# A change to a kernel

A Trainium2 kernel in raw Bass. Each change is traced through the code before it is run; then its result is given, and at the end why.

## The inputs

From the reference program:

~~~python
D_MODEL = 1024
BATCH = 1
SEQ = 256
DEPTH = 1
N_MIXERS = 2
RMS_EPS = 1e-5
SSD_EXPAND = 2
SSD_D_INNER = SSD_EXPAND * D_MODEL
SSD_HEADDIM = 64
SSD_N_HEADS = SSD_D_INNER // SSD_HEADDIM
SSD_N_GROUPS = 4
SSD_HEADS_PER_GROUP = SSD_N_HEADS // SSD_N_GROUPS
SSD_D_STATE = 128
SSD_D_CONV = 4
SSD_CHUNK = 128
SSD_GN = SSD_N_GROUPS * SSD_D_STATE
SSD_CONV_DIM = SSD_D_INNER + 2 * SSD_GN
SSD_IN_DIM = SSD_D_INNER + SSD_CONV_DIM + SSD_N_HEADS
DA_HEAD_DIM = 64
DA_N_HEADS = D_MODEL // (2 * DA_HEAD_DIM)
DA_Q_BLOCK = 128
MEM_LEN = 256
XA_N_HEADS = 4
XA_HEAD_DIM = D_MODEL // XA_N_HEADS
N_EXPERTS = 32
TOP_K = 4
D_FF = D_MODEL
SWIGLU_LIMIT = 7.0
SWIGLU_ALPHA = 1.702
MOE_BLOCK = 256
N_SSD_LAYERS = (DEPTH + N_MIXERS - 1) // N_MIXERS
N_DA_LAYERS = DEPTH // N_MIXERS
kernel_name = 'hybrid_ssd_diffattn_memxattn_moe'
~~~

The reference program's inputs, by name, type and shape:

~~~text
x: float32 [1, 256, 1024]
mem: float32 [1, 256, 1024]
mixer_norm: float32 [1, 1024]
xattn_norm: float32 [1, 1024]
mem_norm: float32 [1, 1024]
ffn_norm: float32 [1, 1024]
ssd_w_in: float32 [1, 1024, 5152]
ssd_conv_w: float32 [1, 4, 3072]
ssd_conv_b: float32 [1, 3072]
ssd_dt_bias: float32 [1, 32]
ssd_a_log: float32 [1, 32]
ssd_d: float32 [1, 32]
ssd_norm: float32 [1, 2048]
ssd_w_out: float32 [1, 2048, 1024]
da_w_qkv: float32 [0, 1024, 3072]
da_lambda_q1: float32 [0, 64]
da_lambda_k1: float32 [0, 64]
da_lambda_q2: float32 [0, 64]
da_lambda_k2: float32 [0, 64]
da_subln: float32 [0, 128]
da_w_o: float32 [0, 1024, 1024]
xa_w_q: float32 [1, 1024, 1024]
xa_w_kv: float32 [1, 1024, 2048]
xa_w_o: float32 [1, 1024, 1024]
moe_w_router: float32 [1, 1024, 32]
moe_b_router: float32 [1, 32]
moe_w_gate_up: float32 [1, 32, 1024, 2048]
moe_b_gate_up: float32 [1, 32, 2048]
moe_w_down: float32 [1, 32, 1024, 1024]
moe_b_down: float32 [1, 32, 1024]
final_norm: float32 [1024]
~~~

## The kernel

This version passes the check below. Parts that the changes do not touch are left out, as marked.

~~~python
from contextlib import ExitStack
import concourse.bass as bass
from concourse import mybir
F32 = mybir.dt.float32
F32R = mybir.dt.float32r
I32 = mybir.dt.int32
U32 = mybir.dt.uint32
ALU = mybir.AluOpType
ACT = mybir.ActivationFunctionType
AX_X = mybir.AxisListType.X
ds = bass.ds
P = 128
SEQ = 256
TC = SEQ // P
D = 1024
KD = D // P
DI = 2048
HEADS, HD, GROUPS, HPG = 32, 64, 4, 8
GW_ = DI // GROUPS
NCONV = 3072 // P
XH, XHD = 4, 256
NE, TOPK = 32, 4
SLOTS = 64
CHUNKS = SEQ // SLOTS
NCOL = NE * CHUNKS
DUMMY = NCOL
PAIRS = NE // 2
MAX_EXTRA = TOPK * SEQ // (SLOTS + 1)
EXTRA_PAIRS = (MAX_EXTRA + 1) // 2
EPS = 1e-5
LIMIT, ALPHA = 7.0, 1.702
WP = 4096
EP = 2048
EPIECES = 12
RSLOTS = 8
HSLOTS = 4
def build(nc, x, mem, mixer_norm, xattn_norm, mem_norm, ffn_norm, w_in, conv_w, conv_b, dt_bias, a_log,
          d_skip, ssd_norm, w_out, xa_w_q, xa_w_kv, xa_w_o, w_router, b_router, w_gate_up, b_gate_up,
          w_down, b_down, final_norm, out):
    with ExitStack() as ctx:
        def sb(name, shape, dt=F32):
            return ctx.enter_context(nc.sbuf_tensor(name, shape, dt))
        def sem(name):
            return ctx.enter_context(nc.semaphore(name))
        def big(name, floats):
            start = -(-nc.sbuf_base // 32) * 32
            return sb(name, [P, floats]), start
        ring, ring_at = big("ring", (RSLOTS + HSLOTS) * EP)
        wring, wring_at = big("wring", 3 * WP)
        mid, mid_at = big("mid", HSLOTS * EP)
        h = sb("h", [P, TC, D])
        sq, sq_at = big("sq", 2048)
        def part(base, first, end, r=None, **sizes):
            v = base[:, first:end]
            return v.rearrange(r, **sizes) if r else v
        lo_ring = nc.alloc_sbuf_tensor_at("lo_ring", [P, HSLOTS * EP], F32R, offset=ring_at + 4 * RSLOTS * EP)
        hi_ring = nc.alloc_sbuf_tensor_at("hi_ring", [P, HSLOTS * EP], F32R, offset=mid_at)
        wlo = nc.alloc_sbuf_tensor_at("wlo", [P, 3 * WP], F32R, offset=wring_at)
        act_lo = nc.alloc_sbuf_tensor_at("act_lo", [P, 6144], F32R, offset=ring_at)
        uth = nc.alloc_sbuf_tensor_at("uth", [P, 4096], F32R, offset=ring_at + 4 * 12288)
        sq_lo = nc.alloc_sbuf_tensor_at("sq_lo", [P, 2048], F32R, offset=sq_at)
        xT = part(mid, 0, 2048, r="p (k s) -> p k s", k=KD)
        memT = part(mid, 2048, 4096, r="p (k s) -> p k s", k=KD)
        kT = part(mid, 4096, 6144, r="p (k s) -> p k s", k=KD)
        vb = part(mid, 6144, 8192, r="p (t n) -> p t n", t=TC)
        zs = part(ring, 0, 4096, r="p (t n) -> p t n", t=TC)
        yb = part(ring, 4096, 8192, r="p (t n) -> p t n", t=TC)
        xd = part(ring, 8192, 12288, r="p (t n) -> p t n", t=TC)
        uTh = part(uth, 0, 4096, r="p (k s) -> p k s", k=16)
        uTl = part(act_lo, 0, 4096, r="p (k s) -> p k s", k=16)
        x3 = "p (k s) -> p k s"
        xz = part(hi_ring, 4096, 6144, r=x3, k=KD), part(sq_lo, 0, 2048, r=x3, k=KD)
        xq = part(hi_ring, 0, 2048, r=x3, k=KD), part(act_lo, 4096, 6144, r=x3, k=KD)
        xo = part(hi_ring, 0, 2048, r=x3, k=KD), part(hi_ring, 2048, 4096, r=x3, k=KD)
        uT = part(ring, 12288, 16384, r="p (k s) -> p k s", k=16)
        bcT = part(ring, 16384, 18432, r="p (k s) -> p k s", k=8)
        cv = part(ring, 18432, 20480, r="p (b m s) -> p b m s", b=4, m=2)
        btok = part(ring, 18432, 18944, r="p (g n) -> p g n", g=GROUPS)
        xde = part(ring, 18944, 19456)
        ytmp = part(ring, 19456, 19968)
        cbm = part(ring, 19968, 20224, r="p (b l) -> p b l", b=2)
        mt = part(ring, 20480, 22528, r="p (b h l) -> p b h l", b=2, h=HPG)
        du = part(ring, 22528, 24576, r="p (b h l) -> p b h l", b=2, h=HPG)
        rows_a = part(ring, 20480, 20608)
        rows_b = part(ring, 20608, 20736)
        bg_rows = part(sq, 0, 512, r="p (n f) -> p n f", n=4)
        xn0 = part(ring, 4096, 6144, r="p (t n) -> p t n", t=TC)
        states = part(sq, 0, 2048, r="p (g n) -> p g n", g=GROUPS)
        xn2 = part(sq, 0, 2048, r="p (t n) -> p t n", t=TC)
        qT = part(sq, 0, 2048, r="p (k s) -> p k s", k=KD)
        g_ffn = part(sq, 0, D)
        mask4 = part(sq, D, D + 2 * NCOL, r="p (t c) -> p t c", t=TC)
        pr = part(ring, 6144, 8192, r="p (t h m) -> p t h m", t=TC, h=XH)
        prT = part(mid, 4096, 6144, r="p (h c s) -> p h c s", h=XH, c=2)
        wslot = [part(wring, WP * s, WP * (s + 1)) for s in range(3)]
        at = [3072]
        def late(n, r=None, **kw):
            v = wring[:, at[0]:at[0] + n]
            at[0] += n
            return v.rearrange(r, **kw) if r else v
        g_fin = late(D)
        xn = late(2048, "p (t n) -> p t n", t=TC)
# ... lines 103 to 151 left out
        ps = [ctx.enter_context(nc.psum_tensor(f"ps{b}", [P, 512], F32)) for b in range(8)]
        (ld_x, ld_mem, ld_rows, ld_small, ld_bg, ld_g, ld_bdn, ld_wdt, ld_wrt, cst_step, cst_done) = (
            sem(n) for n in ("ld_x", "ld_mem", "ld_rows", "ld_small", "ld_bg", "ld_g", "ld_bdn", "ld_wdt",
                             "ld_wrt", "cst_step", "cst_done"))
        w_ready = [sem(f"w_ready{s}") for s in range(3)]
        e_ready = [sem(f"e_ready{s}") for s in range(RSLOTS)]
        (e_used, par_ps, par_sb, std, normed, nt_ps, nt_dve, nt_act, dt_ps, dt_e, dt_s, da_ok, ac_ps,
         u_ps, conv_done, silu_done, z_ps, z_done, xs_ps, xs_done, bt_ps, bt_sb, dec_in, dec_ok) = (
            sem(n) for n in ("e_used", "par_ps", "par_sb", "std", "normed", "nt_ps", "nt_dve",
                             "nt_act", "dt_ps", "dt_e", "dt_s", "da_ok", "ac_ps", "u_ps", "conv_done",
                             "silu_done", "z_ps", "z_done", "xs_ps", "xs_done", "bt_ps", "bt_sb", "dec_in",
                             "dec_ok"))
        (du_ok, prep_ps, diff_ok, cb_ok, exp_ok, mt_ok, main_ps, st_ok, xde_ok, y_read, u_ok, ssu_ok, kv_ps,
         kv_sb, stdu, un_ok, ut_ps, ut_hi, ut_lo, wo_ps, h_ok) = (
            sem(n) for n in ("du_ok", "prep_ps", "diff_ok", "cb_ok", "exp_ok", "mt_ok", "main_ps", "st_ok",
                             "xde_ok", "y_read", "u_ok", "ssu_ok", "kv_ps", "kv_sb", "stdu", "un_ok", "ut_ps",
                             "ut_hi", "ut_lo", "wo_ps", "h_ok"))
        (q_ps, q_sb, sc_ps, nmax, pexp, pn_ok, pT_ps, pT_sb, pv_ps, pv_sb) = (
            sem(n) for n in ("q_ps", "q_sb", "sc_ps", "nmax", "pexp", "pn_ok", "pT_ps", "pT_sb", "pv_ps",
                             "pv_sb"))
        (rt_ps, lmax, rexp, mask_ok, gate_ok, rank_ps, cnt_ps, val_ok, pos_ps, pick_ok, lst_ps, lst_ok) = (
            sem(n) for n in ("rt_ps", "lmax", "rexp", "mask_ok", "gate_ok", "rank_ps", "cnt_ps", "val_ok",
                             "pos_ps", "pick_ok", "lst_ps", "lst_ok"))
        stack_ok, fadd, ld_gf, wh_ok, wl_ok, xz_hi, xz_lo, oh_ok = (
            sem(n) for n in ("stack_ok", "fadd", "ld_gf", "wh_ok", "wl_ok", "xz_hi", "xz_lo", "oh_ok"))
        (hi_ok, lo_ok, hot_ok, gathered, xh_ok, xs_ok, gv_ok, t_ps, gu_free, gb_ok, sg_ok, av_ok, sc_ok, st_ps,
         sT_ok, y_ok, fin_ps, fsum, stdf, o_ok, ld_out) = (
            sem(n) for n in ("hi_ok", "lo_ok", "hot_ok", "gathered", "xh_ok", "xs_ok", "gv_ok", "t_ps",
                             "gu_free", "gb_ok", "sg_ok", "av_ok", "sc_ok", "st_ps", "sT_ok", "y_ok", "fin_ps", "fsum", "stdf", "o_ok", "ld_out"))
        def cols(w, row0, c0):
            return w[row0:row0 + D, c0:c0 + 512].rearrange("(k p) n -> p k n", p=P)
        pieces = [cols(w_in, 0, DI + DI), cols(w_in, 0, DI + DI + 512)]
        pieces += [cols(w_in, 0, DI + 512 * n) for n in range(4)]
        pieces += [cols(w_in, 0, 512 * n) for n in range(4)]
        pieces += [cols(xa_w_kv, 0, 512 * n) for n in range(3)]
        pieces += [cols(w_out, D * k, 512 * n) for k in range(2) for n in range(2)]
        pieces += [cols(xa_w_kv, 0, 512 * 3)]
        pieces += [cols(xa_w_q, 0, 512 * n) for n in range(2)]
        pieces += [cols(xa_w_o, 0, 512 * n) for n in range(2)]
        W_U, W_Z, W_OUT, W_Q, W_O = 0, 6, 13, 18, 20
        KV_PIECE = (10, 11, 12, 17)
        KV_BANK = (0, 1, 0, 1, 0, 1, 0, 7)
        KV_FILL = (2, 1, 1, 1, 1, 1, 1, 1)
        def used(n):
            if n < W_Z:
                return u_ps, 2 * (n - W_U) + 2
            if n < KV_PIECE[0]:
                return z_ps, 2 * (n - W_Z) + 2
            if n in KV_PIECE:
                return kv_ps, 2 * KV_PIECE.index(n) + 2
            if n < W_Q:
                return wo_ps, (1, 2, 5, 6)[n - W_OUT]
            return (q_ps, 2 * (n - W_Q) + 2) if n < W_O else (wo_ps, 9 + n - W_O)
        SPLIT = (6, 7, 8, 9, 13, 14, 15, 16, 18, 19, 20, 21)
        even, odd = ((lo_ring, 2), (lo_ring, 3)), ((lo_ring, 1), (hi_ring, 0))
        late_ = ((lo_ring, 0), (lo_ring, 1)), ((lo_ring, 2), (lo_ring, 3))
        HI_AT = (even, odd, even, odd) + 4 * late_
        HI_FREE = ((), (), ((z_ps, 1), (z_ps, 2)), ((z_ps, 3), (z_ps, 4)), (), (),
                   ((wo_ps, 1),) * 2, ((wo_ps, 2),) * 2, ((wo_ps, 5),) * 2, ((wo_ps, 6),) * 2,
                   ((q_ps, 2),) * 2, ((q_ps, 4),) * 2)
        def w_parts(n, k):
            base, slot = HI_AT[SPLIT.index(n)][k // 4]
            c0 = EP * slot + 512 * (k % 4)
            return base[:, c0:c0 + 512], wlo[:, WP * (n % 3) + 512 * k:WP * (n % 3) + 512 * (k + 1)]
        def w_half(n, half):
            base, slot = HI_AT[SPLIT.index(n)][half]
            c0 = WP * (n % 3) + EP * half
            return wring[:, c0:c0 + EP], base[:, EP * slot:EP * (slot + 1)], wlo[:, c0:c0 + EP]
        def wpiece(n):
            return wslot[n % 3].rearrange("p (k n) -> p k n", k=KD)
        gu_dram = w_gate_up.rearrange("e (k p) (a g n) -> e g a p k n", p=P, a=2, g=2)
        dn_dram = w_down.rearrange("e (k p) n -> e p k n", p=P)
        def view(base, slot, s):
            return base[:, EP * slot:EP * (slot + 1)].rearrange("p (k n) -> p k n", k=4 if s < 8 else 2)
        def raw(n):
            return view(ring, n % RSLOTS, n % EPIECES)
        def split(s):
            return view(hi_ring, s % HSLOTS, s), view(lo_ring, s % HSLOTS, s)
        def load_expert_piece(sp, e, n):
            s = n % EPIECES
            if s < 8:
                k = 4 * (s // 2 % 2)
                src = gu_dram[e, s // 4, s % 2, :, k:k + 4, :]
            else:
                k = 2 * (s - 8)
                src = dn_dram[e, :, k:k + 2, :]
            sp.dma_start(raw(n), src).then_inc(e_ready[n % RSLOTS], 16)
        block = ctx.enter_context(nc.Block())
        @block.sync
        def _(sp):
# ... lines 242 to 267 left out
            sp.wait_ge(wo_ps, 10)
            sp.dma_start(g_fin, final_norm.partition_broadcast(P)).then_inc(ld_gf, 16)
            sp.dma_start(ysb[0:NE, :], b_down).then_inc(ld_bdn, 16)
            with sp.Fori(0, PAIRS - 1, 1) as i:
# ... lines 272 to 291 left out
        def _(pool):
            step = [0]
            def settle(ins):
                ins.then_inc(cst_step, 1)
                step[0] += 1
                pool.wait_ge(cst_step, step[0])
# ... lines 298 to 316 left out
            pool.wait_ge(da_ok, 1)
            pool.wait_ge(z_ps, 8)
            for i in range(2 * GROUPS):
                g, c = i // 2, i % 2
# ... lines 321 to 326 left out
        def _(pe):
            mm, tr = nc.tensor.matmul, nc.tensor.transpose
            def take(n):
                pe.wait_ge(w_ready[n % 3], 16 * (n // 3 + 1))
                return wpiece(n)
# ... lines 332 to 334 left out
            tr(ps[7][:, 128:168], rows_b[0:40, :], ident[0:40, 0:40]).then_inc(par_ps, 1)
            def norm_transposes(n, src, bank0=0, filler=None):
                for t in range(TC):
                    pe.wait_ge(normed, 2 * n + t + 1)
                    for b in range(4):
                        for k in (2 * b, 2 * b + 1):
                            at_ = (k % 2) * SEQ + t * P
                            last = tr(ps[bank0 + b][:, at_:at_ + P], src[:, t, k * P:(k + 1) * P], ident)
                        if t == TC - 1:
                            last.then_inc(nt_ps, 1)
                    if t == 0 and filler:
                        filler(t)
            def await_nt(n):
                pe.wait_ge(nt_dve, 4 * n + 4)
                pe.wait_ge(nt_act, 4 * n + 4)
            norm_transposes(0, xn0)
            await_nt(0)
            def dt_and_biases():
                pe.wait_ge(ld_wdt, 16)
                for t in range(TC):
                    for k in range(KD):
                        last = mm(ps[6][:, HEADS * t:HEADS * (t + 1)], xT[:, k, P * t:P * (t + 1)],
                                  wdt[:, k, :], start=k == 0, stop=k == KD - 1)
                last.then_inc(dt_ps, 1)
                pe.wait_ge(ld_bg, 16)
                for n in range(4):
                    last = tr(ps[5][:, n * P:(n + 1) * P], bg_rows[:, n, :], ident)
                last.then_inc(par_ps, 1)
            def project_T(n, banks, src, done, guard):
                w = take(n)
                for b in range(2):
                    guard(b)
                    for m in range(2):
                        for k in range(KD):
                            c0 = (2 * b + m) * P
                            last = mm(ps[banks[b]][:, SEQ * m:SEQ * (m + 1)], w[:, k, c0:c0 + P], src[:, k, :],
                                      start=k == 0, stop=k == KD - 1)
                    last.then_inc(done, 1)
            def split_tokens(n, t, bank, x_hl, k0=0, ks=range(KD), start=True, stop=True):
                xh, xl = x_hl
                for k in ks:
                    if k % 4 == 0:
                        pe.wait_ge(wl_ok, 2 * SPLIT.index(n) + k // 4 + 1)
                    wh, wl = w_parts(n, k)
                    tok = slice(P * t, P * (t + 1))
                    mm(ps[bank][:, :], xh[:, k0 + k, tok], wh, start=start and k == 0, stop=False)
                    mm(ps[bank][:, :], xh[:, k0 + k, tok], wl, start=False, stop=False)
                    last = mm(ps[bank][:, :], xl[:, k0 + k, tok], wh, start=False, stop=stop and k == KD - 1)
                return last
            for p in range(6):
                project_T(W_U + p, (2 * (p % 2), 2 * (p % 2) + 1), xT, u_ps,
                          lambda b: pe.wait_ge(conv_done, 2 * (p - 2) + b + 1) if p >= 2 else None)
                if p == 0:
                    dt_and_biases()
            def x_tokens(q):
                pe.wait_ge(silu_done, 2 * q + 6)
                for t in range(TC):
                    if q >= 1:
                        pe.wait_ge(xs_done, 2 * (q - 1) + t + 1)
                    for m in range(4):
                        last = tr(ps[4 + t][:, P * m:P * (m + 1)], uT[:, 4 * q + m, P * t:P * (t + 1)], ident)
                    last.then_inc(xs_ps, 1)
            for q in range(4):
                for half in range(2):
                    for t in range(TC):
                        if half == 0:
                            if q >= 2:
                                pe.wait_ge(z_done, 2 * (q - 2) + t + 1)
                            else:
                                pe.wait_ge(conv_done, 9 + 2 * q + t)
                        last = split_tokens(W_Z + q, t, 2 * (q % 2) + t, xz, ks=range(4 * half, 4 * half + 4))
                        if half == 1:
                            last.then_inc(z_ps, 1)
                if q == 0:
                    pe.wait_ge(par_sb, 2)
                    pe.wait_ge(dt_e, 1)
                    norm_transposes(1, vb, 4)
                else:
                    if q == 1:
                        await_nt(1)
# ... lines 415 to 485 left out
            for j in range(8):
# ... lines 487 to 491 left out
                for k in (2 * j, 2 * j + 1):
                    for t in range(TC):
                        at_ = (k % 2) * SEQ + t * P
                        last = tr(ps[(j + 2) % 4][:, at_:at_ + P], yb[:, t, k * P:(k + 1) * P], ident)
                last.then_inc(ut_ps, 1)
            pe.wait_ge(y_read, 8)
            for kh in range(2):
                pe.wait_ge(ut_lo, 4 * kh + 4)
                for n, t in ((0, 0), (0, 1), (1, 0), (1, 1)) if kh == 0 else ((0, 0), (1, 0), (0, 1), (1, 1)):
                    last = split_tokens(W_OUT + 2 * kh + n, t, 4 + 2 * n + t, (uTh, uTl), k0=KD * kh,
                                        start=kh == 0, stop=kh == 1)
                    if t == 1 or kh == 1:
                        last.then_inc(wo_ps, 1)
            keys_values(12)
            keys_values(13)
            pe.wait_ge(kv_sb, 7)
            norm_transposes(2, xn2)
            await_nt(2)
            for a in range(2):
                for b in range(2):
                    for m in range(2):
                        for k in range(KD):
                            if k % 4 == 0:
                                pe.wait_ge(wl_ok, 2 * SPLIT.index(W_Q + a) + k // 4 + 1)
                            wh, wl = w_parts(W_Q + a, k)
                            c0, dst = (2 * b + m) * P, ps[4 + 2 * a + b][:, SEQ * m:SEQ * (m + 1)]
                            mm(dst, wh[:, c0:c0 + P], xq[0][:, k, :], start=k == 0, stop=False)
                            mm(dst, wh[:, c0:c0 + P], xq[1][:, k, :], start=False, stop=False)
                            last = mm(dst, wl[:, c0:c0 + P], xq[0][:, k, :], start=False, stop=k == KD - 1)
                    last.then_inc(q_ps, 1)
            for hd in range(XH):
                pe.wait_ge(q_sb, hd + 1)
                for t in range(TC):
                    for kk in (2 * hd, 2 * hd + 1):
                        last = mm(ps[hd][:, SEQ * t:SEQ * (t + 1)], qT[:, kk, P * t:P * (t + 1)], kT[:, kk, :],
                                  start=kk == 2 * hd, stop=kk == 2 * hd + 1)
                last.then_inc(sc_ps, 1)
            keys_values(14)
            keys_values(15)
            for hd in range(XH):
                if hd == XH - 1:
                    pe.wait_ge(kv_sb, 8)
                pe.wait_ge(pn_ok, 2 * hd + 2)
                for mc in range(2):
                    for t in range(TC):
                        at_ = mc * SEQ + t * P
                        last = tr(ps[4 + hd][:, at_:at_ + P], pr[:, t, hd, P * mc:P * (mc + 1)], ident)
                last.then_inc(pT_ps, 1)
            for hd in range(XH):
                pe.wait_ge(pT_sb, hd + 1)
                for dv in range(2):
                    for mc in range(2):
                        c0 = XHD * hd + P * dv
                        last = mm(ps[hd][:, SEQ * dv:SEQ * (dv + 1)], vb[:, mc, c0:c0 + P], prT[:, hd, mc, :],
                                  start=mc == 0, stop=mc == 1)
                last.then_inc(pv_ps, 1)
# ... lines 548 to 551 left out
            def start_sums(t):
                for n in range(2):
                    mm(ps[4 + 2 * n + t][:, :], ident, h[:, t, 512 * n:512 * (n + 1)], start=True, stop=True)
# ... lines 555 to 565 left out
            mm(ps[1][:, NE:2 * NE], stri, mask[:, 1, :], start=True, stop=False)
            mm(ps[1][:, NE:2 * NE], ones, mask[:, 0, :], start=False, stop=True).then_inc(rank_ps, 1)
            for t in range(TC):
                last = mm(ps[3][:, 64:65], mask4[:, t, :], ones[:, 0:1], start=t == 0, stop=t == TC - 1)
            last.then_inc(cnt_ps, 1)
            def scatter_transpose(bank, count):
                pe.wait_ge(sc_ok, count)
                for t in range(TC):
                    last = tr(ps[bank][:, P * t:P * (t + 1)], scat[:, t, :], ident)
                last.then_inc(st_ps, 1)
            def scatter(j, y_count, t_count):
                pe.wait_ge(y_ok, y_count)
                pe.wait_ge(sT_ok, t_count)
                for n in range(2):
                    for t in range(TC):
                        last = mm(ps[4 + 2 * n + t][:, :], scatT[:, j, P * t:P * (t + 1)],
                                  ysb[:, 512 * n:512 * (n + 1)], start=False, stop=True,
                                  skip_group_check=True)
                return last
            def gather(count):
                pe.wait_ge(hot_ok, count)
                for k in range(KD):
                    for t in range(TC):
                        last = mm(ps[k // 4][:, P * (k % 4):P * (k % 4 + 1)], xn[:, t, P * k:P * (k + 1)],
                                  onehot[:, t, :], start=t == 0, stop=t == TC - 1)
                    if k % 4 == 3:
                        last.then_inc(gathered, 1)
            gather(1)
            pe.wait_ge(stack_ok, 1)
            scatter_transpose(2, 1)
            pe.wait_ge(val_ok, 1)
# ... lines 597 to 607 left out
            def expert_pass(i, j, further):
                def parts(s):
                    pe.wait_ge(lo_ok, 2 * EPIECES * i + (EPIECES * j + s + 1))
                    return split(s)
                if j == 0:
                    pe.wait_ge(xs_ok, 2 * i + (4 if further else 2))
                else:
                    pe.wait_ge(gu_free, 4 * i + 2)
# ... lines 616 to 669 left out
        def _(act):
            def fn(out_, in_, func, **kw):
                return nc.scalar.activation(out_, in_, func, **kw)
# ... lines 673 to 676 left out
            def norm_stats(n, src, junk):
                for t in range(TC):
                    if n >= 2:
                        act.wait_ge(h_ok, 4 * (n - 2) + 2 * t + 2)
                    fn(junk[:, t, :], src[:, t, :], ACT.Square, accum_out=nrm[:, n, t:t + 1])
                    act.drain()
                    fn(nrm[:, n, t:t + 1], nrm[:, n, t:t + 1], ACT.Sqrt, bias=eps[:, 0:1],
                       scale=1.0 / D).then_inc(std, 1)
            def load_sqrt():
                fn(warm[:, 0:1], eps[:, 0:1], ACT.Sqrt)
                act.drain()
            def norm_out(n, dst, gains, bank0=0):
                for k in range(4, KD):
                    act.wait_ge(nt_ps, 4 * n + k // 2 + 1)
                    src = ps[bank0 + k // 2][:, SEQ * (k % 2):SEQ * (k % 2 + 1)]
                    scale = 1.0 if gains is None else parT[:, gains + k:gains + k + 1]
                    fn(dst[:, k, :], src, ACT.Copy, scale=scale).then_inc(nt_act, 1)
            def w_hi(n, half):
                i = SPLIT.index(n)
                act.wait_ge(w_ready[n % 3], 16 * (n // 3 + 1))
                if HI_FREE[i]:
                    signal, count = HI_FREE[i][half]
                    act.wait_ge(signal, count)
                raw_, hi, _ = w_half(n, half)
                fn(hi, raw_, ACT.Copy).then_inc(wh_ok, 1)
            act.wait_ge(cst_done, 1)
            load_sqrt()
            act.wait_ge(ld_x, 32)
            norm_stats(0, h, xn0)
            act.wait_ge(par_sb, 1)
            norm_out(0, xT, g_mix)
            act.wait_ge(ld_small, 64)
            fn(aneg[:, :], small[:, 1, :], ACT.Exp)
            act.wait_ge(dt_e, 1)
            fn(dta[:, :, :], dta[:, :, :], ACT.Exp).then_inc(dt_s, 1)
            act.wait_ge(ld_mem, 16)
            norm_stats(1, vb, part(ring, 8192, 10240, r="p (t n) -> p t n", t=TC))
            for n in range(12):
                if n == 2:
                    act.wait_ge(nt_dve, 4)
                    fn(xz[0], xT[:, :, :], ACT.Copy).then_inc(xz_hi, 1)
                if n in (9, 10):
                    w_hi(W_Z, n - 9)
                act.wait_ge(conv_done, n + 1)
                p, b = n // 2, n % 2
                dst = bcT[:, 4 * p + 2 * b:4 * p + 2 * b + 2, :] if p < 2 else \
                    uT[:, 4 * (p - 2) + 2 * b:4 * (p - 2) + 2 * b + 2, :]
                fn(dst, cv[:, n % 4, :, :], ACT.Silu).then_inc(silu_done, 1)
            act.drain()
            w_hi(W_Z + 1, 0)
            w_hi(W_Z + 1, 1)
            norm_out(1, memT, g_mem, 4)
            for n in range(8):
                q, t = n // 2, n % 2
                act.wait_ge(z_ps, n + 1)
                fn(zs[:, t, 512 * q:512 * (q + 1)], ps[2 * (q % 2) + t][:, :], ACT.Silu).then_inc(z_done, 1)
                if q < 2:
                    w_hi(W_Z + q + 2, t)
            act.wait_ge(bt_ps, 1)
            act.drain()
            fn(btok, ps[7][:, :].rearrange("p (g n) -> p g n", g=GROUPS), ACT.Copy).then_inc(bt_sb, 1)
            act.wait_ge(dec_in, 1)
            fn(dec[:, :, :], dec[:, :, :], ACT.Exp).then_inc(dec_ok, 1)
            def square_u(i):
                g, c = i // 2, i % 2
                u = slice(GW_ * g, GW_ * (g + 1))
                act.wait_ge(u_ok, i + 1)
                fn(zs[:, c, u], yb[:, c, u], ACT.Square, accum_out=ssu[:, i:i + 1])
            def state_out(i):
                if i % 2 == 0:
                    act.wait_ge(main_ps, i + 1)
                    fn(states[:, i // 2, :], ps[6][:, :], ACT.Copy).then_inc(st_ok, 1)
            def kv_out(i):
                act.wait_ge(kv_ps, i + 1)
                src = ps[KV_BANK[i]][:, :]
                if i < 4:
                    fn(kT[:, 2 * i:2 * i + 2, :], src.rearrange("p (m s) -> p m s", m=2),
                       ACT.Copy).then_inc(kv_sb, 1)
                else:
                    n = (i - 4) // 2
                    fn(vb[:, i % 2, 512 * n:512 * (n + 1)], src, ACT.Copy).then_inc(kv_sb, 1)
            for i in range(2 * GROUPS):
                act.wait_ge(diff_ok, i + 1)
# ... lines 760 to 796 left out
            for b in range(4):
                act.wait_ge(q_ps, b + 1)
                fn(qT[:, 2 * b:2 * b + 2, :], ps[4 + b][:, :].rearrange("p (m s) -> p m s", m=2), ACT.Copy,
                   scale=XHD ** -0.5).then_inc(q_sb, 1)
# ... lines 801 to 808 left out
            for hd in range(XH):
                act.wait_ge(pv_ps, hd + 1)
                fn(xo[0][:, 2 * hd:2 * hd + 2, :], ps[hd][:, :].rearrange("p (m s) -> p m s", m=2),
                   ACT.Copy).then_inc(oh_ok, 1)
                if hd >= 2:
                    w_hi(W_O, hd - 2)
# ... lines 815 to 823 left out
            def tokens_hi(count):
                for b in range(2):
                    act.wait_ge(gathered, count + b)
                    fn(xs[:, 4 * b:4 * b + 4, :, 0:SLOTS],
                       ps[b][:, :].rearrange("p (k j s) -> p k j s", k=4, j=2), ACT.Copy).then_inc(xh_ok, 1)
            def scatter_out(j, bank, count):
                act.wait_ge(st_ps, count)
                fn(scatT[:, j, :], ps[bank][:, 0:SEQ], ACT.Copy).then_inc(sT_ok, 1)
            def down_out(used_count):
                act.wait_ge(e_used, used_count)
                for n in range(2):
                    fn(ysb[:, 512 * n:512 * (n + 1)], ps[2 + n][:, :], ACT.Copy).then_inc(y_ok, 1)
            tokens_hi(1)
            scatter_out(1, 2, 1)
            def expert_pass(i, j, further):
                def hi(s):
                    n = EPIECES * j + s
                    act.wait_ge(e_ready[n % RSLOTS], 48 * i + 16 * (n // RSLOTS + 1))
                    act.wait_ge(e_used, 2 * EPIECES * i + (n + 1))
                    fn(split(s)[0], raw(n), ACT.Copy).then_inc(hi_ok, 1)
                def gate_up_out(g):
                    act.wait_ge(e_used, 2 * EPIECES * i + (HSLOTS + EPIECES * j + 4 * g + 4))
                    for a in range(2):
                        c0 = 1024 * g + 512 * a
                        fn(gus[:, c0:c0 + 512], ps[2 * g + a][:, :], ACT.Copy).then_inc(gv_ok, 1)
                for s in range(4):
                    hi(s)
# ... lines 851 to 886 left out
            for t in range(TC):
                act.wait_ge(fadd, t + 1)
                fn(rst[:, 4, t:t + 1], rst[:, 4, t:t + 1], ACT.Sqrt, bias=eps[:, 0:1],
                   scale=1.0 / D).then_inc(stdf, 1)
        @block.vector
        def _(dve):
            v = nc.vector
            dve.wait_ge(cst_done, 1)
            v.tensor_tensor(stack[:, :], ident[:, 0:SLOTS], ident[:, SLOTS:P], ALU.add).then_inc(stack_ok, 1)
            dve.wait_ge(par_ps, 1)
            v.tensor_copy(parT[:, 0:120], ps[7][:, 0:120])
            v.tensor_copy(parT[:, 120:160], ps[7][:, 128:168]).then_inc(par_sb, 1)
            def norm_chunk(n, t, dst, src, gains=None):
                dve.wait_ge(std, 2 * n + t + 1)
                v.reciprocal(rst[:, n, t:t + 1], nrm[:, n, t:t + 1])
                dve.drain()
                if gains is None:
                    v.tensor_scalar(dst[:, t, :], src[:, t, :], rst[:, n, t:t + 1], None,
                                    ALU.mult).then_inc(normed, 1)
                else:
                    v.scalar_tensor_tensor(out=dst[:, t, :], in0=src[:, t, :], scalar=rst[:, n, t:t + 1],
                                           in1=gains, op0=ALU.mult, op1=ALU.mult).then_inc(normed, 1)
            def norm_out(n, dst, gains, bank0=0):
                for k in range(4):
                    dve.wait_ge(nt_ps, 4 * n + k // 2 + 1)
                    src = ps[bank0 + k // 2][:, SEQ * (k % 2):SEQ * (k % 2 + 1)]
                    if gains is None:
                        v.tensor_copy(dst[:, k, :], src).then_inc(nt_dve, 1)
                    else:
                        v.tensor_scalar(dst[:, k, :], src, parT[:, gains + k:gains + k + 1], None,
                                        ALU.mult).then_inc(nt_dve, 1)
            for t in range(TC):
                norm_chunk(0, t, xn0, h)
            norm_out(0, xT, g_mix)
            dve.wait_ge(dt_ps, 1)
            dve.wait_ge(ld_small, 64)
            v.tensor_tensor(dtv[:, :, :], ps[6][:, 0:64].rearrange("p (t n) -> p t n", t=TC),
                            small[:, 0, :].unsqueeze(1).to_broadcast([P, TC, HEADS]), ALU.add)
            dve.drain()
            v.tensor_scalar(dta[:, :, :], dtv[:, :, :], 0.0, None, ALU.min)
            dve.drain()
            v.tensor_scalar(dtv[:, :, :], dtv[:, :, :], 0.0, None, ALU.max)
            dve.drain()
            v.tensor_tensor(dta[:, :, :], dta[:, :, :], dtv[:, :, :], ALU.subtract).then_inc(dt_e, 1)
            dve.wait_ge(dt_s, 1)
            v.tensor_scalar(dtb_[:, :, :], dta[:, :, :], 2.0, None, ALU.add)
            dve.drain()
            v.reciprocal(dtb_[:, :, :], dtb_[:, :, :])
            dve.drain()
            v.tensor_tensor(dta[:, :, :], dta[:, :, :], dtb_[:, :, :], ALU.mult)
            dve.drain()
            v.tensor_tensor(dtb_[:, :, :], dta[:, :, :], dta[:, :, :], ALU.mult)
            dve.drain()
            v.tensor_scalar(acm[:, :, :], dtb_[:, :, :], 1.0 / 17, None, ALU.mult)
            for n in (15, 13, 11, 9, 7, 5, 3):
                dve.drain()
# ... lines 943 to 947 left out
            dve.drain()
            v.scalar_tensor_tensor(out=dtv[:, :, :], in0=dta[:, :, :], scalar=2.0, in1=dtv[:, :, :],
                                   op0=ALU.mult, op1=ALU.add)
            dve.drain()
            for t in range(TC):
                last = v.scalar_tensor_tensor(out=dta[:, t, :], in0=dtv[:, t, :], scalar=-1.0, in1=aneg[:, :],
                                              op0=ALU.mult, op1=ALU.mult)
            last.then_inc(da_ok, 1)
            dve.wait_ge(par_ps, 2)
            v.tensor_copy(bguT[:, :], ps[5][:, :]).then_inc(par_sb, 1)
            def w_lo(n, half):
                raw_, hi, lo_ = w_half(n, half)
                dve.wait_ge(wh_ok, 2 * SPLIT.index(n) + half + 1)
                v.tensor_tensor(lo_, raw_, hi.bitcast(F32), ALU.subtract).then_inc(wl_ok, 1)
            for n in range(12):
                if n == 4:
                    dve.wait_ge(xz_hi, 1)
                    v.tensor_tensor(xz[1], xT[:, :, :], xz[0].bitcast(F32), ALU.subtract).then_inc(xz_lo, 1)
                if n == 8:
                    for t in range(TC):
                        norm_chunk(1, t, vb, vb)
                if n >= 10:
                    w_lo(W_Z, n - 10)
                p, b = n // 2, n % 2
                c0 = (16 + 4 * p if p < 2 else 4 * (p - 2)) + 2 * b
                dve.wait_ge(u_ps, n + 1)
                if n >= 4:
                    dve.wait_ge(silu_done, n - 3)
                for m in range(2):
                    w = convw_c + 3 * NCONV + c0 + m
                    v.tensor_scalar(cv[:, n % 4, m, :], ps[2 * (p % 2) + b][:, SEQ * m:SEQ * (m + 1)],
                                    parT[:, w:w + 1], parT[:, convb_c + c0 + m:convb_c + c0 + m + 1],
                                    ALU.mult, ALU.add)
                for j in (2, 1, 0):
                    dve.drain()
                    for m in range(2):
                        w = convw_c + j * NCONV + c0 + m
                        back = 3 - j
                        src = ps[2 * (p % 2) + b][:, SEQ * m:SEQ * (m + 1) - back]
                        last = v.scalar_tensor_tensor(out=cv[:, n % 4, m, back:], in0=src,
                                                      scalar=parT[:, w:w + 1], in1=cv[:, n % 4, m, back:],
                                                      op0=ALU.mult, op1=ALU.add)
                last.then_inc(conv_done, 1)
            w_lo(W_Z + 1, 0)
            w_lo(W_Z + 1, 1)
            norm_out(1, memT, g_mem, 4)
            def by_head(ap):
                return ap.rearrange("p (j d) -> p j d", d=HD)
            def spread(ap):
                return ap.unsqueeze(2).to_broadcast([P, HPG, HD])
# ... lines 998 to 1009 left out
            v.tensor_copy(dec[:, 1, :], acm[:, 1, :])
            v.tensor_tensor(dec[:, 0, :], ps[6][:, 64:96], acm[:, 0, :], ALU.subtract).then_inc(dec_in, 1)
            def decays(i):
                g, c = i // 2, i % 2
                dve.wait_ge(prep_ps, i + 1)
                v.tensor_tensor(cbm[:, i % 2, :], ps[4][:, 0:P], tri, ALU.mult).then_inc(cb_ok, 1)
                for j in range(HPG):
                    hcol = HPG * g + j
                    last = v.tensor_scalar(mt[:, i % 2, j, :], ps[2 + j // 4][:, P * (j % 4):P * (j % 4 + 1)],
                                           acm[:, c, hcol:hcol + 1], 0.0, ALU.subtract, ALU.min)
                last.then_inc(diff_ok, 1)
# ... lines 1021 to 1045 left out
            for i in range(2 * GROUPS):
                g, c = i // 2, i % 2
                gs = slice(GW_ * g, GW_ * (g + 1))
                v.tensor_scalar(yb[:, c, gs], yb[:, c, gs], rsu[:, i:i + 1], None, ALU.mult).then_inc(un_ok, 1)
            w_lo(W_OUT, 0)
            w_lo(W_OUT, 1)
# ... lines 1052 to 1063 left out
            def add_out(first, t):
                for n in range(2):
                    dve.wait_ge(wo_ps, first + 2 * t + n)
                    r = h[:, t, 512 * n:512 * (n + 1)]
                    v.tensor_tensor(r, r, ps[4 + 2 * n + t][:, :], ALU.add).then_inc(h_ok, 1)
# ... lines 1069 to 1072 left out
            for b in range(4):
                dve.wait_ge(nt_act, 8 + b + 1)
                for k in (2 * b, 2 * b + 1):
                    last = v.scalar_tensor_tensor(out=xq[1][:, k, :], scalar=parT[:, g_xa + k:g_xa + k + 1],
                                                  in0=ps[b][:, SEQ * (k % 2):SEQ * (k % 2 + 1)],
                                                  in1=xq[0][:, k, :].bitcast(F32), op0=ALU.mult, op1=ALU.subtract)
                last.then_inc(nt_dve, 1)
            w_lo(W_Q, 1)
            w_lo(W_Q + 1, 0)
# ... lines 1082 to 1097 left out
            for hd in range(XH):
                dve.wait_ge(oh_ok, hd + 1)
                dst = slice(2 * hd, 2 * hd + 2)
                v.tensor_tensor(xo[1][:, dst, :], ps[hd][:, :].rearrange("p (m s) -> p m s", m=2),
                                xo[0][:, dst, :].bitcast(F32), ALU.subtract).then_inc(pv_sb, 1)
                if hd >= 2:
                    w_lo(W_O, hd - 2)
# ... lines 1105 to 1118 left out
            dve.drain()
            v.tensor_scalar(gsum[:, :, 0], mx8[:, :, 0], -1.0, None, ALU.mult).then_inc(lmax, 1)
            for t in range(TC):
                v.max_index(ix8[:, t, :], mx8[:, t, :], lg[:, t, :])
# ... lines 1123 to 1154 left out
            def one_hot(column):
                for j in range(2):
                    for t in range(TC):
                        last = v.tensor_scalar(onehot[:, t, SLOTS * j:SLOTS * (j + 1)], iota[:, 0:SLOTS],
                                               rank[:, t, ds(column[j], 1)], None, ALU.is_equal)
                last.then_inc(hot_ok, 1)
            def tokens_lo(count):
                for b in range(2):
                    dve.wait_ge(xh_ok, count + b)
                    v.tensor_tensor(xs[:, 4 * b:4 * b + 4, :, SLOTS:2 * SLOTS],
                                    ps[b][:, :].rearrange("p (k j s) -> p k j s", k=4, j=2),
                                    xs[:, 4 * b:4 * b + 4, :, 0:SLOTS].bitcast(F32), ALU.subtract).then_inc(xs_ok, 1)
            one_hot([0, 1])
            v.memset(scat[:, :, :], 0.0)
# ... lines 1169 to 1183 left out
            def expert_pass(i, j, further, column, expert):
                def lo(s):
                    n = EPIECES * j + s
                    hi, lo_ = split(s)
                    dve.wait_ge(hi_ok, 2 * EPIECES * i + (n + 1))
                    v.tensor_tensor(lo_, raw(n), hi.bitcast(F32), ALU.subtract).then_inc(lo_ok, 1)
                dve.wait_ge(st_ps, 2 * i + (j + 1))
                for t in range(TC):
# ... lines 1192 to 1196 left out
                for g in range(2):
# ... lines 1198 to 1203 left out
                    dve.drain()
                    v.tensor_scalar(gu[:, g, 0:4, :], gu[:, g, 0:4, :], LIMIT, None, ALU.min).then_inc(gb_ok, 1)
                    v.tensor_scalar(gu[:, g, 4:8, :], gu[:, g, 4:8, :], LIMIT, -LIMIT, ALU.min, ALU.max)
                dve.drain()
# ... lines 1208 to 1218 left out
                for g in range(2):
                    v.tensor_tensor(act_s[:, 4 * g:4 * g + 4, SLOTS:2 * SLOTS],
                                    act_f[:, 4 * g:4 * g + 4, :], act_s[:, 4 * g:4 * g + 4, 0:SLOTS].bitcast(F32),
                                    ALU.subtract).then_inc(av_ok, 1)
                lo(10)
                lo(11)
# ... lines 1225 to 1231 left out
            with dve.Fori(0, EXTRA_PAIRS, 1) as q:
                with dve.If(extra > 2 * q):
# ... lines 1234 to 1241 left out
                    for j in range(2):
                        expert_pass(i, j, True, column[j], expert[j])
            dve.wait_ge(ld_gf, 16)
            for t in range(TC):
                dve.wait_ge(fsum, t + 1)
                v.tensor_tensor(rst[:, 4, t:t + 1], nrm[:, 4 + t, 0:1], nrm[:, 4 + t, 1:2], ALU.add).then_inc(fadd, 1)
            for t in range(TC):
                dve.wait_ge(stdf, t + 1)
# ... lines 1250 to 1256 left out
_INS = ["x", "mem", "mixer_norm", "xattn_norm", "mem_norm", "ffn_norm", "ssd_w_in", "ssd_conv_w", "ssd_conv_b",
# ... lines 1258 to 1260 left out
def kernel(**inputs):
# ... lines 1262 to 1266 left out
    for name in _INS:
# ... lines 1268 to 1271 left out
        args.append(nc.dram_tensor(f"in_{name}", a.shape, mybir.dt.from_np(a.dtype), kind="ExternalInput").ap())
    args.append(nc.dram_tensor("out", (SEQ, D), F32, kind="ExternalOutput").ap())
# ... lines 1274 to 1277 left out
~~~

## The check

Each version is built for the chip and then run in the instruction-level simulator with its race detector on. The run must end, and the outputs must be finite and agree with the reference within bounds. A version can fail by a data race, a semaphore race, a deadlock, NaN or inf, wrong values, a read of memory that it has not written, or a refusal by the build. The simulator fills memory that was never written with NaN and refuses most reads of bytes that still belong to an earlier tile.

## Change 1, to the kernel above

~~~diff
--- before.py
+++ after.py
@@ -172,8 +172,8 @@
         (rt_ps, lmax, rexp, mask_ok, gate_ok, rank_ps, cnt_ps, val_ok, pos_ps, pick_ok, lst_ps, lst_ok) = (
             sem(n) for n in ("rt_ps", "lmax", "rexp", "mask_ok", "gate_ok", "rank_ps", "cnt_ps", "val_ok",
                              "pos_ps", "pick_ok", "lst_ps", "lst_ok"))
-        stack_ok, fadd, ld_gf, wh_ok, wl_ok, xz_hi, xz_lo, oh_ok = (
-            sem(n) for n in ("stack_ok", "fadd", "ld_gf", "wh_ok", "wl_ok", "xz_hi", "xz_lo", "oh_ok"))
+        stack_ok, fadd, ld_gf, wh_ok, wl_ok, xz_hi, oh_ok = (
+            sem(n) for n in ("stack_ok", "fadd", "ld_gf", "wh_ok", "wl_ok", "xz_hi", "oh_ok"))
         (hi_ok, lo_ok, hot_ok, gathered, xh_ok, xs_ok, gv_ok, t_ps, gu_free, gb_ok, sg_ok, av_ok, sc_ok, st_ps,
          sT_ok, y_ok, fin_ps, fsum, stdf, o_ok, ld_out) = (
             sem(n) for n in ("hi_ok", "lo_ok", "hot_ok", "gathered", "xh_ok", "xs_ok", "gv_ok", "t_ps",
@@ -202,11 +202,12 @@
             if n < W_Q:
                 return wo_ps, (1, 2, 5, 6)[n - W_OUT]
             return (q_ps, 2 * (n - W_Q) + 2) if n < W_O else (wo_ps, 9 + n - W_O)
-        SPLIT = (6, 7, 8, 9, 13, 14, 15, 16, 18, 19, 20, 21)
+        SPLIT = (2, 3, 4, 5, 6, 7, 8, 9, 13, 14, 15, 16, 18, 19, 20, 21)
         even, odd = ((lo_ring, 2), (lo_ring, 3)), ((lo_ring, 1), (hi_ring, 0))
+        over_zs = (act_lo, 0), (act_lo, 1)
         late_ = ((lo_ring, 0), (lo_ring, 1)), ((lo_ring, 2), (lo_ring, 3))
-        HI_AT = (even, odd, even, odd) + 4 * late_
-        HI_FREE = ((), (), ((z_ps, 1), (z_ps, 2)), ((z_ps, 3), (z_ps, 4)), (), (),
+        HI_AT = (even, over_zs, even, over_zs) + (even, odd, even, odd) + 4 * late_
+        HI_FREE = ((), (), ((u_ps, 6),) * 2, ((u_ps, 8),) * 2, ((u_ps, 10),) * 2, (), ((z_ps, 1), (z_ps, 2)), ((z_ps, 3), (z_ps, 4)), (), (),
                    ((wo_ps, 1),) * 2, ((wo_ps, 2),) * 2, ((wo_ps, 5),) * 2, ((wo_ps, 6),) * 2,
                    ((q_ps, 2),) * 2, ((q_ps, 4),) * 2)
         def w_parts(n, k):
@@ -381,8 +382,21 @@
                     mm(ps[bank][:, :], xh[:, k0 + k, tok], wl, start=False, stop=False)
                     last = mm(ps[bank][:, :], xl[:, k0 + k, tok], wh, start=False, stop=stop and k == KD - 1)
                 return last
+            def split_T(n, banks, x_hl, done, guard):
+                for b in range(2):
+                    guard(b)
+                    for m in range(2):
+                        for k in range(KD):
+                            if k % 4 == 0:
+                                pe.wait_ge(wl_ok, 2 * SPLIT.index(n) + k // 4 + 1)
+                            wh, wl = w_parts(n, k)
+                            c0, dst = (2 * b + m) * P, ps[banks[b]][:, SEQ * m:SEQ * (m + 1)]
+                            mm(dst, wh[:, c0:c0 + P], x_hl[0][:, k, :], start=k == 0, stop=False)
+                            mm(dst, wh[:, c0:c0 + P], x_hl[1][:, k, :], start=False, stop=False)
+                            last = mm(dst, wl[:, c0:c0 + P], x_hl[0][:, k, :], start=False, stop=k == KD - 1)
+                    last.then_inc(done, 1)
             for p in range(6):
-                project_T(W_U + p, (2 * (p % 2), 2 * (p % 2) + 1), xT, u_ps,
+                (project_T if p < 2 else split_T)(W_U + p, (2 * (p % 2), 2 * (p % 2) + 1), xT if p < 2 else xz, u_ps,
                           lambda b: pe.wait_ge(conv_done, 2 * (p - 2) + b + 1) if p >= 2 else None)
                 if p == 0:
                     dt_and_biases()
@@ -508,17 +522,7 @@
             norm_transposes(2, xn2)
             await_nt(2)
             for a in range(2):
-                for b in range(2):
-                    for m in range(2):
-                        for k in range(KD):
-                            if k % 4 == 0:
-                                pe.wait_ge(wl_ok, 2 * SPLIT.index(W_Q + a) + k // 4 + 1)
-                            wh, wl = w_parts(W_Q + a, k)
-                            c0, dst = (2 * b + m) * P, ps[4 + 2 * a + b][:, SEQ * m:SEQ * (m + 1)]
-                            mm(dst, wh[:, c0:c0 + P], xq[0][:, k, :], start=k == 0, stop=False)
-                            mm(dst, wh[:, c0:c0 + P], xq[1][:, k, :], start=False, stop=False)
-                            last = mm(dst, wl[:, c0:c0 + P], xq[0][:, k, :], start=False, stop=k == KD - 1)
-                    last.then_inc(q_ps, 1)
+                split_T(W_Q + a, (4 + 2 * a, 5 + 2 * a), xq, q_ps, lambda b: None)
             for hd in range(XH):
                 pe.wait_ge(q_sb, hd + 1)
                 for t in range(TC):
@@ -705,6 +709,8 @@
             norm_stats(0, h, xn0)
             act.wait_ge(par_sb, 1)
             norm_out(0, xT, g_mix)
+            act.wait_ge(nt_dve, 4)
+            fn(xz[0], xT[:, :, :], ACT.Copy).then_inc(xz_hi, 1)
             act.wait_ge(ld_small, 64)
             fn(aneg[:, :], small[:, 1, :], ACT.Exp)
             act.wait_ge(dt_e, 1)
@@ -712,11 +718,8 @@
             act.wait_ge(ld_mem, 16)
             norm_stats(1, vb, part(ring, 8192, 10240, r="p (t n) -> p t n", t=TC))
             for n in range(12):
-                if n == 2:
-                    act.wait_ge(nt_dve, 4)
-                    fn(xz[0], xT[:, :, :], ACT.Copy).then_inc(xz_hi, 1)
-                if n in (9, 10):
-                    w_hi(W_Z, n - 9)
+                if n in (1, 2, 3, 4, 5, 6, 7, 8, 9, 10):
+                    w_hi(2 + (n - 1) // 2, (n - 1) % 2)
                 act.wait_ge(conv_done, n + 1)
                 p, b = n // 2, n % 2
                 dst = bcT[:, 4 * p + 2 * b:4 * p + 2 * b + 2, :] if p < 2 else \
@@ -918,6 +921,8 @@
             for t in range(TC):
                 norm_chunk(0, t, xn0, h)
             norm_out(0, xT, g_mix)
+            dve.wait_ge(xz_hi, 1)
+            v.tensor_tensor(xz[1], xT[:, :, :], xz[0].bitcast(F32), ALU.subtract)
             dve.wait_ge(dt_ps, 1)
             dve.wait_ge(ld_small, 64)
             v.tensor_tensor(dtv[:, :, :], ps[6][:, 0:64].rearrange("p (t n) -> p t n", t=TC),
@@ -960,14 +965,11 @@
                 dve.wait_ge(wh_ok, 2 * SPLIT.index(n) + half + 1)
                 v.tensor_tensor(lo_, raw_, hi.bitcast(F32), ALU.subtract).then_inc(wl_ok, 1)
             for n in range(12):
-                if n == 4:
-                    dve.wait_ge(xz_hi, 1)
-                    v.tensor_tensor(xz[1], xT[:, :, :], xz[0].bitcast(F32), ALU.subtract).then_inc(xz_lo, 1)
                 if n == 8:
                     for t in range(TC):
                         norm_chunk(1, t, vb, vb)
-                if n >= 10:
-                    w_lo(W_Z, n - 10)
+                if n >= 2:
+                    w_lo(2 + (n - 2) // 2, (n - 2) % 2)
                 p, b = n // 2, n % 2
                 c0 = (16 + 4 * p if p < 2 else 4 * (p - 2)) + 2 * b
                 dve.wait_ge(u_ps, n + 1)
~~~

### Trace

1. The diff, hunk by hunk.
 - Semaphores: `xz_lo` goes.
 - Tables: `SPLIT` gains pieces 2 to 5. `over_zs` (act_lo slots 0 and 1, ring floats 0..4095) is added. `HI_AT` and `HI_FREE` grow.
 - PE: `split_T` is added, used for u pieces 2 to 5 from `xz`, into banks 0..3 with `u_ps`.
 - PE: the q projection is rewritten as `split_T` with `xq`, banks 4..7.
 - ACT: the copy to `xz[0]` moves from loop trip 2 to just after `norm_out(0, xT, g_mix)`.
 - ACT loop: `w_hi` on trips 1..10.
 - DVE: the subtract into `xz[1]` moves from trip 4 to just after `norm_out(0, ...)`, without an increment.
 - DVE loop: `w_lo` on trips 2..11.

2. Is anything left waiting on `xz_lo`? The diff removes its one increment and no wait, and no printed line waits on it. The order of `xz[1]` before the PE's reads must now come from a later DVE increment. `split_T` first waits `wl_ok >= 1`, raised by `w_lo(2, 0)` behind the subtract in the DVE's strict FIFO, with many completed instructions and drains between. That closes it.

3. Table lengths. `SPLIT` has 16 entries. `HI_AT` is 4 + 4 + 8 = 16. `HI_FREE` is two empty, `u_ps` 6, 8, 10, one empty, two `z_ps` pairs, two empty, four `wo_ps`, two `q_ps`, making 16. Pieces 2, 4 and 6 all use lo_ring slots 2 and 3; piece 4 waits `u_ps` 6 (piece 2 raises 5 and 6) and piece 6 waits `u_ps` 10 (piece 4 raises 9 and 10). Pieces 3 and 5 use `over_zs`; piece 5 waits `u_ps` 8, raised last by piece 3. Piece 7 keeps cv and xT, written after ACT has seen `conv_done` 12, so the xT readers have ended. Consistent.

4. Do the counts of `wh_ok` and `wl_ok` match? ACT trip 1 gives `w_hi(2,0)`, trip 5 `w_hi(4,0)`, trip 10 `w_hi(6,1)`, for `wh_ok` 1, 5 and 10. DVE trip 2 waits `wh_ok` 1, trip 6 waits 5, trip 11 waits 10. The two calls for piece 7 use 11 and 12. They agree.

5. Can the new chain deadlock? Start: ACT trip 1 follows `conv_done` 1, so DVE trip 2 proceeds and `u_ps` 3 comes from piece 1. Middle: DVE trip 6 needs `wh_ok` 5, from ACT trip 5, which needs `conv_done` 5 and `u_ps` 6. PE piece 2, b=1 guards on `conv_done` 2 and `wl_ok` 2, both past. Last: DVE trip 10 needs `wh_ok` 9, from ACT trip 9 after `conv_done` 9 and `u_ps` 10; piece 4, b=1 guards on `conv_done` 6 and `wl_ok` 6. Piece n+3 can be loaded once `used(n)` holds, for example piece 5 after `u_ps` 6; the issuing lines are left out. No cycle shows.

6. Memory under the moved hi parts. lo_ring slot 2 starts at ring 20480, where `rows_a` and `rows_b` sit. The PE reads them before `par_ps` 1, and ACT has waited `par_sb` 1. `over_zs` is overwritten by `zs` only after `z_ps` 1, which the PE raises after piece 5. Whatever lines 103 to 151 place elsewhere is not visible.

7. Operands of `split_T`: in each product both operands are F32R, with 256 moving columns and one 2 KiB bank. `start=k == 0` for m=1 clears the bank's bits after the m=0 group has ended, so its data stays. The q call gives banks (4,5) and (6,7), identical to the removed loop. Legal.

8. The moved ACT copy reads all of xT: `act.wait_ge(nt_dve, 4)` then `fn(xz[0], xT[:, :, :], ACT.Copy)`. Chunks 0..3 come from the DVE and are covered. Chunks 4..7 were written by the four ACT instructions directly before, which raise `nt_act`; ACT waits on no `nt_act` value and does not drain. Previously `norm_stats(1)` with its `act.drain()` stood between. Is issue order enough? The Trainium skill's VectorE page says a same-engine read after write is not made safe by program order, and gives a stale ScalarE case too. The nearest writer is k = 7, immediately in front apart from a semaphore wait. `nt_dve` 4 says nothing of ACT's own writes of chunks 4..7. This is an unordered pair.

9. The moved DVE write: `xz[1]` is `part(sq_lo, 0, 2048)`, and `sq_lo` is at `sq_at`, the bytes of `sq`. What else lives there at this time? `bg_rows = part(sq, 0, 512)`, loaded under `ld_bg` and read by the PE in `dt_and_biases`:
`pe.wait_ge(ld_bg, 16)` then `tr(ps[5][:, n * P:(n + 1) * P], bg_rows[:, n, :], ident)` with `par_ps` 2.
Before the change the subtract sat at trip 4, after `dve.wait_ge(par_ps, 2)`. Now it follows only `dve.wait_ge(xz_hi, 1)`.

10. Does `xz_hi` imply that the transposes are over? ACT raises it after `par_sb` 1, `nt_ps` 4 and `nt_dve` 4. `par_sb` 1 needs only `par_ps` 1, the early transpose of the rows. The PE meanwhile goes through `await_nt(0)`, 16 k-steps of piece 0 in two banks, 16 dt matmuls, then `dt_ps`, then the bg transposes. None of these feeds `xz_hi`. Even `dt_ps` is waited by the DVE only after the subtract, and it precedes the transposes anyway.

11. Could the reverse order hold, with the PE or the load waiting for the subtract? The subtract raises nothing; the next DVE increment is `dt_e`, behind `dt_ps`. The PE's bg transposes wait only for `ld_bg`. The load's issue line is left out, but no gate on it could order the PE's later read before a DVE write that waits for neither. So the write to `sq` floats 0..511 and the PE's read of `bg_rows` are unordered. In likely timing the subtract lands during piece 0 and also destroys the gate/up biases.

12. Weighing: step 9 is a missing order between DVE and PE on every schedule, and step 8 is a second unordered access on ACT. Wrong biases would follow, but the race detector meets the conflicting accesses near the start, before any output comparison. The semaphore counts hold and no deadlock was found. The forecast is a data race on `sq` between the `xz[1]` subtract and the `bg_rows` transposes, possibly preceded by the xT read on ACT, which is the same class.

Verdict before the run: it fails with a data race (chance of passing: 3 in 100).

### Result

The version failed with a data race.

~~~text
RaceCondition: Single-core race (core 0)
READ(mid) without proper synchronization with prior op WRITE(mid) which is Activation instruction #10, but this READ is only synchronized with Activation instructions through #9.
Prior Instruction I-3308 : ACT Activation wait:S[nt_ps]>=3 out=[dt.float32@mid_set+1024:[[8192, 128], [1, 256]]] in=[dt.float32@ps2_set:[[512, 128], [1, 256]], 0, dt.float32@parT_set+124:[[160, 128], [1, 1]], 0] func=ActivationFunctionType.Copy  update:S[nt_act]++1
Current Instruction I-3316 : ACT Activation wait:S[nt_dve]>=4 out=[dt.float32r@hi_ring_50_set+4096:[[8192, 128], [1, 2048]]] in=[dt.float32@mid_set:[[8192, 128], [1, 2048]], 0, 1, 0] func=ActivationFunctionType.Copy  update:S[xz_hi]++1
~~~

## Trying a fix

Step 8 found this: I-3316, the copy to `xz[0]`, reads `mid`, where I-3308 (Activation #10, k = 4, offset 1024) writes; order reaches only #9. A drain supplies it. Steps 9 to 11 give the second race, so the `xz[1]` subtract moves behind `par_ps` 2.

~~~diff
--- before.py
+++ after.py
@@ -711,4 +711,5 @@
             norm_out(0, xT, g_mix)
             act.wait_ge(nt_dve, 4)
+            act.drain()
             fn(xz[0], xT[:, :, :], ACT.Copy).then_inc(xz_hi, 1)
             act.wait_ge(ld_small, 64)
@@ -922,6 +923,4 @@
                 norm_chunk(0, t, xn0, h)
             norm_out(0, xT, g_mix)
-            dve.wait_ge(xz_hi, 1)
-            v.tensor_tensor(xz[1], xT[:, :, :], xz[0].bitcast(F32), ALU.subtract)
             dve.wait_ge(dt_ps, 1)
             dve.wait_ge(ld_small, 64)
@@ -961,4 +960,6 @@
             dve.wait_ge(par_ps, 2)
             v.tensor_copy(bguT[:, :], ps[5][:, :]).then_inc(par_sb, 1)
+            dve.wait_ge(xz_hi, 1)
+            v.tensor_tensor(xz[1], xT[:, :, :], xz[0].bitcast(F32), ALU.subtract)
             def w_lo(n, half):
                 raw_, hi, lo_ = w_half(n, half)
~~~

The drain completes chunks 4 to 7 before the copy. `par_ps` 2 puts the subtract after the `bg_rows` transposes, and `wl_ok` 1 still follows it before `split_T` reads `xz`. No count changes, and `xz_hi` needs nothing from the moved subtract, so no cycle arises. The risk lies in left-out lines: a buffer in ring 0..4095, ring 20480..24575 or mid 4096..6143, now written earlier, or a literal `wh_ok` or `wl_ok` count. A pass is more likely than not. Chance of passing: 77 in 100.

The patched version passed the check.

The pass confirms that the patched version has no race the detector finds, no deadlock and right values; it was not run on a chip. It cures both faults. The drain is the order the copy needs, and the subtract's new place still writes `xz[1]` before the DVE loop, and now after the `bg_rows` transposes. The moved subtract was not tested alone, so its need rests on the code. The forecast's worry over left-out buffers and counts did not come true.

## Why change 1 failed

The deciding rule is the message's own: issue order on one engine does not order a read after a write, and the wait on `nt_dve` covers only the DVE's chunks, since the DVE had not waited for ACT's chunks 4 to 7. The Trainium skill's VectorE page agrees, with one measured ScalarE case, an accumulator output used as `scale`. Before the change the copy stood in loop trip 2, behind `norm_stats(1, ...)` and its `act.drain()`.

The second fault has another rule: two views of the same bytes need an order between the reader of one and the writer of the other, here from `dve.wait_ge(par_ps, 2)`, which the subtract's old place lay behind.

Chip harm from the first pair is unclear. Three ACT writes follow k = 4, and the adjacent k = 7 chunk is read only after 1792 elements.

The trace in hindsight. Step 8 decided it: it names this read and the missing drain. Step 12 ranked it second, "possibly preceded by the xT read on ACT"; the message reports that pair first and never names `sq`. Step 10's "16 k-steps of piece 0 in two banks" is 32 matmuls, 16 per bank; the argument stands.

The second fault, steps 9 to 11, holds from the printed code, and would likely spoil the biases on a chip. No run showed it on its own: the first run stopped at the ACT pair, and the patched version mends both at once. The pass settles the count and deadlock doubts of steps 3 to 5 for the simulator. Steps 5, 6 and 11 leaned partly on left-out loads or placements.

To carry over. When a read is moved earlier on its own engine, list every writer of the range it reads and every drain or wait it used to sit behind; a wait on another engine's semaphore does not cover chunks this engine wrote, unless that engine had itself waited for their completion. For a moved write, also list the aliased views whose readers its old position had waited for.
